# A change to a kernel

A Trainium2 kernel in raw Bass. Each change is traced through the code before it is run; then its result is given, and at the end why.

## The inputs

From the reference program:

~~~python
D_MODEL = 1024
BATCH = 1
SEQ = 512
DEPTH = 1
D_MIX = D_MODEL
C_CONV = D_MIX // 2
C_POOL = D_MIX - C_CONV
CONV_HEADS = 8
CONV_WIDTH = 31
POOL_WINDOWS = (2, 4, 8, 16)
N_POOL_GROUPS = len(POOL_WINDOWS)
POOL_GROUP = C_POOL // N_POOL_GROUPS
D_IN = 2 * C_CONV + C_POOL
D_FF = ((8 * D_MODEL // 3 + 255) // 256) * 256
RMS_EPS = 1e-6
LN_EPS = 1e-5
DEPTH_2 = 2
CHUNK = 64
Q_BLOCK = 128
N_A_LAYERS = DEPTH_2 // 2
N_B_LAYERS = DEPTH_2 - N_A_LAYERS
HEAD_DIM = 64
FOX_HEADS = D_MODEL // HEAD_DIM
DIFF_HEADS = D_MODEL // (2 * HEAD_DIM)
DIFF_V_DIM = 2 * HEAD_DIM
D_FF_2 = 2816
CONV_WIDTH_2 = 3
ROPE_THETA = 10000.0
RMS_EPS_2 = 1e-5
DN_ALPHA = (2 * DEPTH_2) ** 0.25
DN_BETA = (8 * DEPTH_2) ** -0.25
_drawn_inputs = setup_inputs
def setup_inputs(seed=0):
    out = dict(first_inputs(seed))
    for name, value in second_inputs(seed + 1).items():
        if name != "x":
            out[name + "_2"] = value
    return out
def setup_inputs(seed=0):
    import zlib
    import numpy as np
    out = dict(_drawn_inputs(seed))
    spreads = {}
    factors = {'b_in': 5.846, 'ln_b': 5.491, 'b_subln_g_2': 8.0, 'ffn_conv_b_2': 6.331}
    for name, (base, spread) in spreads.items():
        noise = np.random.default_rng([zlib.crc32(name.encode()), seed]).standard_normal(out[name].shape)
        drawn = base * np.exp(spread * noise) if base else spread * noise
        out[name] = __import__('jax').numpy.asarray(drawn.astype(out[name].dtype))
    for name, factor in factors.items():
        out[name] = (out[name] * factor).astype(out[name].dtype)
    return out
~~~

## The kernel

This version passes the check below. Parts that the changes do not touch are left out, as marked.

~~~python
from contextlib import ExitStack, contextmanager
import numpy as np
import concourse.bass as bass
from concourse import mybir
P = 128
S = 512
D = 1024
DT = D // P
QT = S // P
C_CONV = 512
CT = C_CONV // P
TAPS = 31
WINDOWS = (2, 4, 8, 16)
PAD = 16
D_FF = 2816
FT = D_FF // P
HEAD = 64
FOX_HEADS = D // HEAD
# ... lines 19 to 24 left out
UNITS = DT
UNIT = (8, 8, 4, 4)
LN_EXP_SET = 6
# ... lines 28 to 34 left out
AX_X = mybir.AxisListType.X
OPEN = 1
RAW = 2
SLOTS = 4
HALF = S // 2
LAST_DOWN = (3, 3, 8, 8)
assert sum(LAST_DOWN) == FT
STAGES = {}
# ... lines 43 to 47 left out
    STAGES[_name] = (_item, _turn)
# ... lines 49 to 57 left out
NORMS = ["x", "conv", "out", "down0", "out1", "down1", "out2", "down2"]
NORM = [0, 2, 3, 4, 5, 6, 7]
CENTRED = [NORMS.index(x) for x in ("conv", "out1", "down1", "out2", "down2")]
ENDS = ["out", "down0", "out1", "down1", "out2", "down2"]
TAIL = {x: (6, 7) if x[0] == "o" else (7,) for x in ENDS}
TAIL_BASE = {x: sum(len(TAIL[y]) for y in ENDS[:i]) for i, x in enumerate(ENDS)}
SUM_BASE = {x: DT + sum(DT - len(TAIL[y]) for y in ENDS[:i]) for i, x in enumerate(ENDS)}
def stat(n, h=0):
    return n + 1 if n < 2 else 2 * n - 1 + h
def centred_stat(n, h=0):
    i = CENTRED.index(n)
# ... lines 69 to 76 stand in the diff
                  ("g_ffn", 8), ("g_final", 8), ("ln_attn_g_2", 16), ("ln_attn_b_2", 16),
# ... lines 78 to 81 left out
class Nth:
    def __init__(self, base, it=0, per=0):
        if isinstance(it, int):
            base, it, per = base + it * per, 0, 0
        self.base, self.it, self.per = base, it, per
    def __add__(self, k):
        return Nth(self.base + k, self.it, self.per)
    def times(self, m, k=0):
        return Nth(self.base * m + k, self.it, self.per * m)
    def n(self, k=0):
        return self.base + k if isinstance(self.it, int) else self.it * self.per + (self.base + k)
    def slot(self, size):
        assert self.per % size == 0
        return self.base % size
    def round(self, size, k=0):
        if isinstance(self.it, int):
            return self.base // size + k
        assert self.per % size == 0
        return self.it * (self.per // size) + (self.base // size + k)
class Chain:
    def __init__(self, eng, sem):
        self.eng, self.sem, self.count, self.it, self.per = eng, sem, 0, None, 0
    def did(self, ins):
        ins.then_inc(self.sem, 1)
        self.count += 1
    def sync(self, but=0):
        if self.it is None:
            self.eng.wait_ge(self.sem, self.count - but)
        else:
            self.eng.wait_ge(self.sem, self.it * self.per + self.count)
    def link(self, ins):
# ... lines 113 to 125 stand in the diff
        def sb(name, shape, dt=F32, stack=None):
# ... lines 127 to 129 left out
        def sem(name):
            return ctx.enter_context(nc.semaphore(name))
        def sems(name, n):
            return [sem(f"{name}{i}") for i in range(n)]
        xres = sb("xres", [P, DT, S])
        XH = sb("XH", [P, DT, S], F32R)
        XL = sb("XL", [P, DT, S], F32R)
        raw = sb("raw", [P, RAW, DT, P])
        WH = sb("WH", [P, SLOTS, DT, P], F32R)
        WL = sb("WL", [P, SLOTS, DT, P], F32R)
        par = sb("par", [P, 6 * P])
        ones = sb("ones", [P, P])
# ... lines 142 to 144 left out
        work = sb("work", [P, 6, S])
        small = sb("small", [P, 96])
        tmp = [work[:, 0, :], work[:, 1, :]]
        ring = [work[:, i, :] for i in (0, 1, 4, 5)]
        ssum, ssq = work[:, 2, :], work[:, 3, :]
        odd_taps = work[:, 4, :]
        pairs_of = [work[:, i, :].rearrange("p (a s) -> p a s", a=2) for i in (0, 1, 4)]
        squares = [work[:, 5, i * HALF:(i + 1) * HALF] for i in range(2)]
        mean, square, var, rstd = (small[:, 4 * i + 16:4 * i + 20] for i in range(4))
        first = ExitStack()
# ... lines 155 to 174 left out
        HH = sb("HH", [P, FT, S], F32R, stack=ffn)
        HL = sb("HL", [P, FT, S], F32R, stack=ffn)
        act_g = sb("act_g", [P, 2, S], stack=ffn)
        hid = sb("hid", [P, 2, S], stack=ffn)
        ffn.close()
        att = ExitStack()
        VH = sb("VH", [P, 2, S], F32R, stack=att)
        VL = sb("VL", [P, 2, S], F32R, stack=att)
# ... lines 183 to 186 left out
        pmap = sb("pmap", [P, 4, S], stack=att)
# ... lines 188 to 193 left out
        KB = sb("KB", [P, 2, S], F32R, stack=fox)
# ... lines 195 to 202 left out
        vt = work[:, 0, :]
        rot = work[:, 1, :]
        qk = work[:, 2, :]
# ... lines 206 to 211 stand in the diff
        yout = sb("yout", [P, 2 * QT, S], stack=back)
        back.close()
        lam_row = [small[0:1, 40:42], small[0:1, 42:44], small[0:1, 44:45]]
        bank = [pb("bank0"), pb("bank1")]
        sc = [pb("score0"), pb("score1")]
        tb = [pb("turned0"), pb("turned1")]
# ... lines 218 to 223 stand in the diff
        par_in = sem("par_in")
# ... lines 225 to 231 left out
        item_done = sem("item_done")
        bank_read = sems("bank_read", 2)
# ... lines 234 to 237 left out
        dv = sem("dv")
        av = sem("av")
        gv = sem("gv")
# ... lines 241 to 250 stand in the diff
        rstd_ready = sem("rstd_ready")
        shift_ready = sem("shift_ready")
        rstd_wide = sem("rstd_wide")
        mean_wide = sem("mean_wide")
        xn_ready = sem("xn_ready")
# ... lines 256 to 267 left out
        h_hi = sem("h_hi")
        h_lo = sems("h_lo", 2)
        g_act = sem("g_act")
        ff_lin = sems("ff_lin", 2)
        gate_done = sem("gate_done")
        gate_a, gate_b = sem("gate_a"), sem("gate_b")
        bias_ones = sem("bias_ones")
        q_packed, k_packed = sem("q_packed"), sem("k_packed")
        hid_ready = sems("hid_ready", 2)
        roped = sem("roped")
        rot_ready = sem("rot_ready")
        cc_ready = sem("cc_ready")
        v_turned = sem("v_turned")
        v_hi = sem("v_hi")
        qk_hi = sem("qk_hi")
# ... lines 283 to 292 left out
        lam_a, lam_b, lam_c, lam_d = (sem(f"lam_{x}") for x in "abcd")
# ... lines 294 to 299 left out
        def pcol(name, t):
            return par[:, ROWS0[name][0] + t:ROWS0[name][0] + t + 1]
# ... lines 302 to 307 left out
        def ff_par(layer, what, n):
            return par[:, bass.ds(n + ((2 + 2 * layer + what // 2) * P + (what % 2) * 44), 1)]
# ... lines 310 to 317 left out
        def down_part(i):
            t, j = divmod(i, 4)
            sizes = LAST_DOWN if t == DT - 1 else DOWN
# ... lines 321 to 326 stand in the diff
            return (y_copied[1], (n - 3) // 2) if n in (5, 7) else (y_copied[0], min(n, 5 if n == 6 else n) + 1)
# ... lines 328 to 338 left out
        def _(sp):
# ... lines 340 to 414 left out
            def pack_q(u):
# ... lines 416 to 419 left out
                for e in range(2):
# ... lines 421 to 423 left out
                    sp.dma_start(QB[0:HEAD, u % 2, e, :].bitcast(F32), part_h[0][r, :].bitcast(F32)).then_inc(q_packed, 16)
            def pack_k(u):
                turn = STAGES["qkv1"][1] + 4 * u + 1
# ... lines 427 to 444 stand in the diff
                src = a_in[:, :, c * D + u * P:c * D + (u + 1) * P]
                if j < 2:
                    load(g, src)
# ... lines 448 to 458 stand in the diff
# ... lines 459 to 473 left out
        def _(pool):
# ... lines 475 to 502 left out
            def lows_of_halves(m, follower):
                for h in range(2):
                    c = slice(h * HALF, (h + 1) * HALF)
# ... lines 506 to 513 stand in the diff
                        low(Nth(STAGES[follower][0] + 2), UNIT[2] if follower[0] == "q" else DT)
# ... lines 515 to 622 left out
        def _(pe):
            def product(out_, wh, wl, xh, xl, start, stop):
                pe.matmul(out_, wh, xl, start=start, stop=False)
                pe.matmul(out_, wh, xh, start=False, stop=False)
                return pe.matmul(out_, wl, xh, start=False, stop=stop)
            def step(g, b, hi, lo, k0, k, kt, start, stop):
                if k == 0:
                    pe.wait_ge(w_lo, g.times(2).n(1))
# ... lines 631 to 637 stand in the diff
            def item(g, b, hi, lo, k0, kt, start, stop):
                for k in range(kt):
                    step(g, b, hi, lo, k0, k, kt, start, stop)
            def bank_free(u):
                pe.wait_ge(bank_read[u.slot(2)], u.round(2))
            def two_items(name, ready, order=tuple(range(DT))):
                g, u = STAGES[name]
                for k in order:
                    ready(k)
                    for j in range(2):
# ... lines 648 to 651 left out
                        mm = product(bank[(u + j) % 2][:, :], WH[:, s, k, :], WL[:, s, k, :], XH[:, k, :], XL[:, k, :],
# ... lines 653 to 662 stand in the diff
                    whole(name, j, per=DT, x=(hi, lo))
# ... lines 664 to 683 left out
            def stage_in_halves(name, m):
                g, u = STAGES[name]
                for h in range(2):
# ... lines 687 to 694 left out
                    for k in range(DT):
                        pe.wait_ge(x_top, half_tile(m, h, k) + 1)
                        for j in range(2):
# ... lines 698 to 701 left out
                            pe.matmul(bank[(u + j) % 2][:, c], WH[:, s, k, :], XH[:, k, c], start=k == 0, stop=False)
# ... lines 703 to 709 stand in the diff
                    by_low(DT - 1)
# ... lines 711 to 717 stand in the diff
            def down(name, layer):
                m = 1 + ENDS.index(name)
# ... lines 720 to 748 left out
            def over_channels(to, first, x, qs):
                for n, q in enumerate(qs):
                    mm = pe.matmul(to[:, first + n:first + n + 1], x[:, q * P:(q + 1) * P], ones[:, 0:1], start=True, stop=True)
                return mm
            def widen(to, numbers, qs):
                for n, q in enumerate(qs):
# ... lines 755 to 766 stand in the diff
                widen(wide_rstd[h], rstd, qs).then_inc(rstd_wide, 1)
                if n in CENTRED:
# ... lines 769 to 821 left out
            def head_gates():
                pe.wait_ge(wf_split, 2)
                for k in range(DT):
                    mm = product(ob[0][0:FOX_HEADS, :], wf_h[:, k, :], wf_l[:, k, :], XH[:, k, :], XL[:, k, :], k == 0, k == DT - 1)
                mm.then_inc(gate_done, 1)
# ... lines 827 to 837 left out
            def unit_steps_fed(name, m):
                stage_in_halves(name, m)
# ... lines 840 to 848 stand in the diff
                for q in range(QT):
                    mm = pe.transpose(bank[1][:, q * P:(q + 1) * P], vt[:, q * P:(q + 1) * P], ident[:, :])
# ... lines 851 to 896 left out
            def first_unit(u):
                return isinstance(u.it, int) and u.base == 0
# ... lines 899 to 938 left out
            def diff_slot(u):
# ... lines 940 to 945 stand in the diff
# ... lines 946 to 960 left out
            def mean_square(u):
                pe.wait_ge(sub_sq, u.n(1))
                pe.matmul(ob[1][:, :], ones[:, :], osq[:, :], start=True, stop=True).then_inc(sub_var, 1)
# ... lines 964 to 972 stand in the diff
                    weave(out_steps("out2", ready, range(DT - 1)), diff_slot(au), (0,) * 5 + (2,) * 7)
# ... lines 974 to 983 left out
# ... lines 984 to 991 stand in the diff
                    mm = pe.transpose(y_bank[n][:, k * P:(k + 1) * P], xres[:, 4 * half + k, q * P:(q + 1) * P], ident[:, :])
                mm.then_inc(y_turned, 1)
        @block.scalar
        def _(act):
            own = Chain(act, av)
            def high(g, kt=DT):
                s = g.slot(SLOTS)
                act.wait_ge(w_landed[g.slot(RAW)], g.round(RAW, 1) * 16)
                if not (isinstance(g.it, int) and g.base < SLOTS):
                    act.wait_ge(item_done, g.n(1 - SLOTS))
                for ks in halves(kt):
                    act.activation(WH[:, s, ks, :], raw[:, g.slot(RAW), ks, :], ACT.Copy).then_inc(w_hi, 1)
            def warm(func):
                act.activation(small[:, 90:91], small[:, 46:47], func)
            def root(n, h=None):
                qs = slice(0, QT) if h is None else slice(2 * h, 2 * h + 2)
                act.wait_ge(var_ready, stat(n, h or 0))
                act.activation(rstd[:, qs], var[:, qs], ACT.Sqrt).then_inc(rstd_ready, 1)
# ... lines 1010 to 1038 stand in the diff
                squares_of(1)
# ... lines 1040 to 1115 left out
            norm_in_halves(1, "gu0")
            def hidden_hi(it, j, name):
# ... lines 1118 to 1132 stand in the diff
                act.wait_ge(item_done, STAGES["qkv1"][0])
                act.dma_start(wf[:, :, :], a_in[:, :, 3 * D:3 * D + FOX_HEADS]).then_inc(wf_in, 16)
                act.dma_start(small[0:FOX_HEADS, 48:49], A["a_b_f_2"].rearrange("o h -> h o")).then_inc(wf_in, 16)
# ... lines 1136 to 1145 stand in the diff
                act.activation(pmap[:, n % 4, 0:k], sc[c][:, 0:k], ACT.Exp, bias=small[:, n % 4:n % 4 + 1],
                               accum_out=small[:, 4 + n % 4:5 + n % 4]).then_inc(ex[c], 1)
# ... lines 1148 to 1151 left out
            def value_hi(layer, u):
                act.wait_ge(v_turned, u.n(layer * UNITS + 1))
# ... lines 1154 to 1160 stand in the diff
                if j < 3:
                    high(Nth(STAGES[name][0] + j + 3), (UNIT[3:] + UNIT[:3])[j])
            SLOT_OF_ITEM = (4, 8, 10, 12)
            def fox_part(iu, au):
                for sl in range(13):
# ... lines 1166 to 1178 left out
                    if iu is not None and sl in SLOT_OF_ITEM:
                        j = SLOT_OF_ITEM.index(sl)
                        if j < 2:
                            act.wait_ge(item_done, iu.times(4, STAGES["qkv1"][0] + j + 1).n())
                            if au is not None:
                                act.wait_ge((q_packed, k_packed)[j], iu.times(16 * (6, 10)[j]).n())
# ... lines 1185 to 1219 stand in the diff
            def load_rope():
                act.wait_ge(item_done, STAGES["qkv2"][0])
# ... lines 1222 to 1294 left out
        def _(dve):
# ... lines 1296 to 1321 left out
            def moments(n, width, eps, h=None):
# ... lines 1323 to 1327 left out
                if centred:
# ... lines 1329 to 1332 left out
                    own.link(dve.tensor_scalar(var[:, qs], var[:, qs], 0.0, eps, ALU.max, ALU.add))
                else:
# ... lines 1335 to 1341 stand in the diff
                if t == 0:
                    dve.wait_ge(mean_wide, centred_stat(n))
                return dve.tensor_tensor(dst, dst, sc[1][:, :], ALU.subtract)
            def norm_in_halves(name, factor, gain, in_place=False):
# ... lines 1346 to 1348 left out
                def tail_out(h):
                    c = slice(h * HALF, (h + 1) * HALF)
                    for i, t in enumerate(tail):
                        if h:
# ... lines 1353 to 1382 stand in the diff
                    dst = pairs_of[i % 3]
                    if p == 0:
                        dve.wait_ge(rstd_wide, stat(n, h))
                    if not centred:
                        if i >= 3 and not in_place:
                            dve.wait_ge(x_lo, DT + half_tile(m, 0, 2 * (i - 3)) + 2)
                        for j in range(2):
                            t = 2 * p + j
                            x = xres[:, t, c]
# ... lines 1392 to 1427 stand in the diff
            moments(0, D, RMS_EPS)
# ... lines 1429 to 1498 left out
            def residual(name, items_of_tile, factor, gain, in_place=False):
# ... lines 1500 to 1517 left out
                if len(TAIL[name]) == 1:
# ... lines 1519 to 1544 stand in the diff
                dve.tensor_reduce(small[:, n % 4:n % 4 + 1], sc[c][:, 0:(n // 2 + 1) * P], AX_X, ALU.max, negate=True).then_inc(mx[c], 1)
# ... lines 1546 to 1553 left out
            def fox_part(iu, au):
                for sl in range(13):
# ... lines 1556 to 1576 left out
                    if iu is not None and sl in (4, 8):
                        j = sl // 4 - 1
                        dve.wait_ge(qk_hi, iu.times(2, j).n(1))
# ... lines 1580 to 1605 stand in the diff
# ... lines 1606 to 1695 left out
~~~

## The check

Each version is built for the chip and then run in the instruction-level simulator with its race detector on. The run must end, and the outputs must be finite and agree with the reference within bounds. A version can fail by a data race, a semaphore race, a deadlock, NaN or inf, wrong values, a read of memory that it has not written, or a refusal by the build. The simulator fills memory that was never written with NaN and refuses most reads of bytes that still belong to an earlier tile. The race detector takes semaphore waits and drains, with what follows from them, as order. Queue order serves between TensorE's matmuls and transposes, except in the row-tile case below; on another engine it does not order a compute instruction's write after an earlier compute instruction's read, whatever the distance. It also counts as data races, when nothing orders them, two engines on one PSUM bank and 32-partition quadrant, reads included; two matmuls from different row tiles of one tiling mode into one bank and quadrant; and two Pool instructions in which different Q7 cores both read or both write the same 16 partitions, the cores being counted from each operand's start partition. A wait on an engine's compute instruction covers its earlier compute instructions. Most reads of SBUF or PSUM bytes last written under another tensor's name are refused, padding included.

## Change 1, to the kernel above

~~~diff
--- before.py
+++ after.py
@@ -69,8 +69,8 @@
     return 1 if i == 0 else 2 * i + h
 def half_tile(m, h, t):
     return 2 * DT * (m - 1) + DT * h + t
-def half_res(m, h, t):
-    return DT * (m - 3) + DT // 2 * h + t // 2
+def half_shift(m, h, t):
+    return 2 * DT * (m - 3) + DT * h + t
 ROWS0 = {}
 _row = 0
 for _name, _n in (("g_mix", 8), ("b_in", 12), ("b_dw", 4), ("ln_g", 4), ("ln_b", 4), ("s_pool", 4),
@@ -113,13 +113,13 @@
         self.did(ins)
         self.sync()
     @contextmanager
-    def loop(self, times, per):
+    def loop(self, times, per, first=0):
         start = self.count
-        with self.eng.Fori(0, times) as it:
-            self.it, self.per = it, per
+        with self.eng.Fori(first, times) as it:
+            self.it, self.per, self.count = it, per, start - first * per
             yield it
-            assert self.count - start == per, (self.count - start, per)
-        self.count, self.it = start + per * times, None
+            assert self.count - start == per - first * per, (self.count - start, per)
+        self.count, self.it = start + per * (times - first), None
 def two_blocks(nc, A, out):
     ctx = ExitStack()
     with ctx:
@@ -206,6 +206,7 @@
         osb = work[:, 3, :]
         osq = work[:, 4, :]
         CC = work[:, 5, :].bitcast(F32R)
+        gate_z, gate_e, gate_one = (pmap[0:FOX_HEADS, i, :] for i in (1, 2, 3))
         part_h = [work[:, 1 + j, :].bitcast(F32R) for j in range(2)]
         part_l = [work[:, 3 + j, :].bitcast(F32R) for j in range(2)]
         back = ExitStack()
@@ -218,6 +219,7 @@
         ob = [pb("attended0"), pb("attended1")]
         wide_rstd, wide_mean = [sc[0], tb[0]], [sc[1], tb[1]]
         halves_of = [bank, ob]
+        banks = bank + ob
         y_bank = [ob[0], bank[0], bank[1], ob[1], sc[0], sc[1], ob[0], bank[0]]
         x_in = sems("x_in", X_LOADS)
         rows0_in = sem("rows0_in")
@@ -241,10 +243,9 @@
         sum_tiles = sem("sum_tiles")
         plain_sums = sem("plain_sums")
         half_done = sem("half_done")
-        half_read = sem("half_read")
         half_squared = sem("half_squared")
-        half_sums = sem("half_sums")
-        x_top, x_res, x_resv = sem("x_top"), sem("x_res"), sem("x_resv")
+        tail_read = sem("tail_read")
+        x_top, shifted = sem("x_top"), sem("shifted")
         wf_split = sem("wf_split")
         stats_done = sem("stats_done")
         var_ready = sem("var_ready")
@@ -321,6 +322,8 @@
             return sum(sizes[:j]), sizes[j]
         def halves(kt):
             return slice(0, kt - kt // 2), slice(kt - kt // 2, kt)
+        def ff_banks(it, j):
+            return ob if isinstance(it, int) and j == 1 else bank
         def keys_of(x, head, i):
             return x[:, head, i * P:i * P + (i + 1) * KEYS].rearrange("p (j s) -> p j s", s=KEYS)[:, :, 0:P]
         def y_ready(n):
@@ -427,18 +430,21 @@
                 if u:
                     for c in range(2):
                         sp.wait_ge(s_done[c], 4 * u)
-                else:
-                    sp.wait_ge(cc_ready, 2)
-                for e in range(2):
-                    for lo in range(2):
-                        h = 32 * lo + 2 * u + e
-                        sp.dma_start(KB[HEAD + lo:HEAD + lo + 1, e, :].bitcast(F32), CC[h:h + 1, :].bitcast(F32)).then_inc(k_packed, 16)
                 sp.wait_ge(bank_read[1], turn // 2 + 1)
                 for e in range(2):
                     r = slice(HEAD * e, HEAD * e + HEAD)
                     sp.dma_start(KX[0:HEAD, e, :].bitcast(F32), part_l[1][r, :].bitcast(F32)).then_inc(k_packed, 16)
                     sp.dma_start(KX[HEAD:P, e, :].bitcast(F32), part_h[1][r, :].bitcast(F32)).then_inc(k_packed, 16)
                     sp.dma_start(KB[0:HEAD, e, :].bitcast(F32), part_h[1][r, :].bitcast(F32)).then_inc(k_packed, 16)
+                if u:
+                    pack_bias(u)
+            def pack_bias(u):
+                if u == 0:
+                    sp.wait_ge(cc_ready, 2)
+                for e in range(2):
+                    for lo in range(2):
+                        h = 32 * lo + 2 * u + e
+                        sp.dma_start(KB[HEAD + lo:HEAD + lo + 1, e, :].bitcast(F32), CC[h:h + 1, :].bitcast(F32)).then_inc(k_packed, 16)
             def fox_load(u, j):
                 g = Nth(STAGES["qkv1"][0] + 4 * u + j)
                 c = j if j < 2 else 2
@@ -448,11 +454,13 @@
                 else:
                     load(g, src[:, 4 * (j - 2):4 * (j - 1), :], 4)
             for n in range(4 * UNITS + 8):
-                u, j = divmod(n - 5, 4)
+                u, j = divmod(n - 4, 4)
                 if 0 <= u < UNITS and j == 0:
                     pack_q(u)
                 if 0 <= u < UNITS and j == 1:
                     pack_k(u)
+                if n == 6:
+                    pack_bias(0)
                 if n < 4 * UNITS:
                     fox_load(*divmod(n, 4))
                 else:
@@ -506,8 +514,6 @@
                     for t in range(DT):
                         i = DT * h + t
                         pool.wait_ge(x_top, half_tile(m, h, t) + 1)
-                        if m >= 3:
-                            pool.wait_ge((x_res, x_resv)[t % 2], half_res(m, h, t) + 1)
                         src = pairs_of[i // 2 % 3][:, i % 2, :] if m == 1 else xres[:, t, c]
                         pool.tensor_tensor(XL[:, t, c], src, XH[:, t, c].bitcast(F32), ALU.subtract).then_inc(x_lo, 1)
                     if h == 0:
@@ -631,7 +637,7 @@
                 if k == kt - kt // 2:
                     pe.wait_ge(w_lo, g.times(2).n(2))
                 s = g.slot(SLOTS)
-                mm = product(bank[b][:, :], WH[:, s, k, :], WL[:, s, k, :], hi[:, k0 + k, :], lo[:, k0 + k, :],
+                mm = product(banks[b][:, :], WH[:, s, k, :], WL[:, s, k, :], hi[:, k0 + k, :], lo[:, k0 + k, :],
                              start and k == 0, stop and k == kt - 1)
                 if k == kt - 1:
                     mm.then_inc(item_done, 1)
@@ -653,10 +659,11 @@
                                      k == order[0], k == order[-1])
                         if k == order[-1]:
                             mm.then_inc(item_done, 1)
-            def whole(name, j, it=0, per=4, x=(XH, XL)):
+            def whole(name, j, it=0, per=4, x=(XH, XL), apart=False):
                 u = Nth(STAGES[name][1] + j, it, per)
-                bank_free(u)
-                item(Nth(STAGES[name][0] + j, it, per), u.slot(2), *x, 0, DT, True, True)
+                if not apart:
+                    bank_free(u)
+                item(Nth(STAGES[name][0] + j, it, per), u.slot(2) + 2 * apart, *x, 0, DT, True, True)
             def stage(name, hi=XH, lo=XL):
                 m = 1 + ENDS.index(name)
                 for j in range(2, DT - 2):
@@ -703,7 +710,7 @@
                             pe.matmul(bank[(u + j) % 2][:, c], WL[:, s, k, :], XH[:, k, c], start=False, stop=False)
                         if k:
                             by_low(k - 1)
-                        if h == 0 and k == 1:
+                        if h == 0 and k == 2:
                             half_stats(m, 1)
                         if h == 0 and k == 4:
                             half_widen(m, 1)
@@ -711,7 +718,7 @@
             def gate_and_up(name, m):
                 stage_in_halves(name, m)
                 for j in range(2, 4):
-                    whole(name, j)
+                    whole(name, j, apart=True)
                 with pe.Fori(1, FT // 2) as it:
                     for j in range(4):
                         whole(name, j, it)
@@ -755,12 +762,25 @@
                     mm = pe.transpose(to[:, n * P:(n + 1) * P], numbers[:, q:q + 1].broadcast_to([P, P]), ident[:, :])
                 return mm
             def half_stats(m, h):
-                n, qs = NORM[m], (2 * h, 2 * h + 1)
+                name, n = ENDS[m - 1], NORM[m]
+                tail = TAIL[name]
+                def sums(first, whole_sum, tail_part):
+                    for i, q in enumerate((2 * h, 2 * h + 1)):
+                        to = wide_rstd[h][:, first + i:first + i + 1]
+                        pe.matmul(to, whole_sum[:, q * P:(q + 1) * P], ones[:, 0:1], start=True, stop=False)
+                        for j, t in enumerate(tail):
+                            mm = pe.matmul(to, tail_part(j, t, q, i), ones[:, 0:1], start=False, stop=j == len(tail) - 1)
+                    return mm
+                pe.wait_ge(sum_tiles, SUM_BASE[name] + DT - len(tail))
                 if n in CENTRED:
-                    pe.wait_ge(plain_sums, centred_stat(n, h))
-                    over_channels(wide_rstd[h], 2, ssum, qs)
-                pe.wait_ge(half_sums, 2 * (m - 1) + h + 1)
-                over_channels(wide_rstd[h], 0, ssq, qs).then_inc(stats_done, 1)
+                    if h:
+                        pe.wait_ge(tail_read, TAIL_BASE[name] + len(tail))
+                    else:
+                        for t in tail:
+                            pe.wait_ge(bank_read[t % 2], (STAGES[name][1] + t) // 2 + 1)
+                    sums(2, ssum, lambda j, t, q, i: xres[:, t, q * P:(q + 1) * P])
+                pe.wait_ge(half_squared, 2 * TAIL_BASE[name] + len(tail) * (h + 1))
+                sums(0, ssq, lambda j, t, q, i: squares[j][:, i * P:(i + 1) * P]).then_inc(stats_done, 1)
             def half_widen(m, h):
                 n, qs = NORM[m], (2 * h, 2 * h + 1)
                 pe.wait_ge(rstd_ready, stat(n, h))
@@ -840,9 +860,8 @@
                 if name == "qkv1":
                     head_gates()
                 turn0, item0 = STAGES[name][1], STAGES[name][0]
-                bank_free(Nth(turn0 + 2))
                 for k in range(DT):
-                    step(Nth(item0 + 2 + k // 4), 0, XH, XL, k - k % 4, k % 4, 4, k < 4, k >= 4)
+                    step(Nth(item0 + 2 + k // 4), 3, XH, XL, k - k % 4, k % 4, 4, k < 4, k >= 4)
             def turn_v(name, u):
                 pe.wait_ge(bank_read[0], u.times(4, STAGES[name][1] + 2).round(2, 1))
                 bank_free(u.times(4, STAGES[name][1] + 3))
@@ -940,6 +959,11 @@
                 slot = u.slot(2)
                 first = 4 * UNITS
                 def work_of(sl):
+                    if sl == 1 and first_unit(u):
+                        pe.wait_ge(lam_a, 1)
+                        pe.matmul(tb[0][:, 0:1], ones[0:1, :], lam_row[2], start=True, stop=True).then_inc(lam_b, 1)
+                    if sl == 3 and first_unit(u):
+                        pe.wait_ge(lam_d, 1)
                     if sl == 1:
                         turn_v("qkv2", u)
                     if sl == 2 and not (isinstance(u.it, int) and u.base == 0):
@@ -964,9 +988,6 @@
             def diff_part(iu, au):
                 if au is None:
                     unit_steps_fed("qkv2", 4)
-                    pe.wait_ge(lam_a, 1)
-                    pe.matmul(tb[0][:, 0:1], ones[0:1, :], lam_row[2], start=True, stop=True).then_inc(lam_b, 1)
-                    pe.wait_ge(lam_d, 1)
                 elif iu is None:
                     def ready(k):
                         pe.wait_ge(sub_lo, k + 1 + OPEN)
@@ -984,8 +1005,7 @@
             half_widen(6, 1)
             for n in range(2 * QT):
                 q, half = divmod(n, 2)
-                for ready in (x_res, x_resv):
-                    pe.wait_ge(ready, half_res(6, q // 2, 4 * half + 3) + 1)
+                pe.wait_ge(xn_ready, DT + half_tile(6, q // 2, 4 * half + 3) + 1)
                 if n >= 6:
                     pe.wait_ge(*y_ready(n - 6))
                 for k in range(4):
@@ -1010,29 +1030,36 @@
             def norm_in_halves(m, follower=None, gain=None, tail_done=lambda: None, copies=lambda h: None):
                 name, n = ENDS[m - 1], NORM[m]
                 def squares_of(h):
+                    tail = TAIL[name]
                     if h:
-                        act.wait_ge(half_sums, 2 * (m - 1) + 1)
-                    for i, t in enumerate(TAIL[name]):
+                        act.wait_ge(stats_done, stat(n, 0))
+                    for i, t in enumerate(tail):
                         if h:
-                            act.wait_ge(half_read, TAIL_BASE[name] + i + 1)
+                            act.wait_ge(tail_read, TAIL_BASE[name] + i + 1)
                         else:
                             act.wait_ge(bank_read[t % 2], (STAGES[name][1] + t) // 2 + 1)
                         act.activation(squares[i], xres[:, t, h * HALF:(h + 1) * HALF], ACT.Square).then_inc(half_squared, 1)
+                def shifts(h, p):
+                    i = DT // 2 * h + p
+                    if p == 0:
+                        act.wait_ge(mean_wide, centred_stat(n, h))
+                    if i >= 3:
+                        act.wait_ge(xn_ready, DT + half_tile(m, 0, 2 * (i - 3)) + 2)
+                    for t in (2 * p, 2 * p + 1):
+                        at_t = t + (DT if m > 4 else 0)
+                        act.activation(pairs_of[i % 3][:, t % 2, :], wide_mean[h][:, 0:HALF], ACT.Identity,
+                                       bias=pcol(f"ln_{gain}_b_2", at_t), scale=pcol(f"ln_{gain}_g_2", at_t)).then_inc(shifted, 1)
                 def pair(h, p):
                     c = slice(h * HALF, (h + 1) * HALF)
+                    if n in CENTRED:
+                        shifts(h, p)
+                    if not follower:
+                        return
                     for t in (2 * p, 2 * p + 1):
                         i = DT * h + t
                         act.wait_ge(xn_ready, DT + half_tile(m, h, t) + 1)
-                        ringed = pairs_of[i // 2 % 3][:, i % 2, :]
-                        if m < 3:
-                            src = ringed if m == 1 else xres[:, t, c]
-                            act.activation(XH[:, t, c], src, ACT.Copy).then_inc(x_top, 1)
-                            continue
-                        g, b = (pcol(f"ln_{gain}_{x}_2", (DT if m > 4 else 0) + t) for x in "gb")
-                        if follower:
-                            act.activation(XH[:, t, c], ringed, ACT.Identity, bias=b, scale=g).then_inc(x_top, 1)
-                        if t % 2 == 0:
-                            act.activation(xres[:, t, c], ringed, ACT.Identity, bias=b, scale=g).then_inc(x_res, 1)
+                        src = pairs_of[i // 2 % 3][:, i % 2, :] if m == 1 else xres[:, t, c]
+                        act.activation(XH[:, t, c], src, ACT.Copy).then_inc(x_top, 1)
                 squares_of(0)
                 root(n, 0)
                 pair(0, 0)
@@ -1118,15 +1145,19 @@
                 act.wait_ge(bank_read[1], Nth(STAGES[name][1] + 2 * j + 1, it, 4).round(2, 1))
                 act.activation(HH[:, bass.ds(it * 2 + j, 1), :], hid[:, j:j + 1, :], ACT.Copy).then_inc(h_hi, 1)
             warm(ACT.Silu)
-            with act.Fori(0, FT // 2) as it:
+            def gate_hidden(it, j):
+                g = Nth(STAGES["gu0"][0] + 2 * j, it, 4)
+                act.wait_ge(item_done, g.n(1))
+                act.wait_ge(bank_read[1], Nth(STAGES["gu0"][1] + 2 * j + 1, it, 4).round(2, -1))
+                act.activation(act_g[:, j, :], ff_banks(it, j)[0][:, :], ACT.Silu).then_inc(bank_read[0], 1)
+                high(g + 3)
+                hidden_hi(it, j, "gu0")
+                high(g + 4)
+            for j in range(2):
+                gate_hidden(0, j)
+            with act.Fori(1, FT // 2) as it:
                 for j in range(2):
-                    g = Nth(STAGES["gu0"][0] + 2 * j, it, 4)
-                    act.wait_ge(item_done, g.n(1))
-                    act.wait_ge(bank_read[1], Nth(STAGES["gu0"][1] + 2 * j + 1, it, 4).round(2, -1))
-                    act.activation(act_g[:, j, :], bank[0][:, :], ACT.Silu).then_inc(bank_read[0], 1)
-                    high(g + 3)
-                    hidden_hi(it, j, "gu0")
-                    high(g + 4)
+                    gate_hidden(it, j)
             highs_of_down("down0")
             warm(ACT.Sqrt)
             def load_gates():
@@ -1136,10 +1167,13 @@
             norm_in_halves(2, "qkv1", tail_done=load_gates)
             act.wait_ge(wf_in, 32)
             act.activation(wf_h[:, :, :], wf[:, :, :], ACT.Copy).then_inc(wf_split, 1)
-            act.wait_ge(gate_a, 1)
-            act.activation(tmp[1][0:FOX_HEADS, :], tmp[1][0:FOX_HEADS, :], ACT.Exp).then_inc(gate_b, 1)
-            act.wait_ge(gate_b, 1)
-            act.activation(tmp[1][0:FOX_HEADS, :], tmp[1][0:FOX_HEADS, :], ACT.Ln, bias=1.0).then_inc(gate_b, 1)
+            def head_gates():
+                act.wait_ge(gate_a, 1)
+                act.activation(gate_e, gate_e, ACT.Exp).then_inc(gate_b, 1)
+                act.wait_ge(gate_b, 1)
+                act.activation(gate_e, gate_e, ACT.Ln, bias=1.0).then_inc(gate_b, 1)
+            act.add_instruction(mybir.InstLoadActFuncSet(name=nc.get_next_instruction_name(), act_func_set_id=LN_EXP_SET,
+                                                         engine=mybir.EngineType.Activation, ins=[], outs=[]))
             def exps(n, used):
                 c, k = n % 2, (n // 2 + 1) * P
                 act.wait_ge(mx[c], used.n(1))
@@ -1154,7 +1188,8 @@
                 act.activation(VH[:, u.slot(2), :], bank[1][:, :], ACT.Copy).then_inc(v_hi, 1)
             def value_out(name, iu):
                 act.wait_ge(item_done, iu.times(4, STAGES[name][0] + 4).n())
-                act.activation(vt[:, :], bank[0][:, :], ACT.Copy).then_inc(bank_read[0], 1)
+                src = ob[1] if isinstance(iu.it, int) and iu.base == 0 else bank[0]
+                act.activation(vt[:, :], src[:, :], ACT.Copy).then_inc(bank_read[0], 1)
             def unit_high(name, iu, j):
                 high(iu.times(4, STAGES[name][0] + j + 2), (UNIT[2:] + UNIT[:2])[j])
             def first_high(name, j):
@@ -1185,35 +1220,40 @@
                             act.activation(part_h[j], bank[j][:, :], ACT.Copy,
                                            scale=1.0 if j else HEAD ** -0.5).then_inc(qk_hi, 1)
                         if j == 3:
+                            if au is None:
+                                head_gates()
                             value_out("qkv1", iu)
                         if au is None:
                             first_high("qkv1", j)
                         else:
                             unit_high("qkv1", iu, j)
-            act.wait_ge(cc_ready, 2)
             weave_units(act.Fori, fox_part)
             highs("out1")
             warm(ACT.Sqrt)
             norm_in_halves(3, "gu1", "attn")
             def conv_hidden(name, layer):
                 warm(ACT.Silu)
-                with act.Fori(0, FT // 2) as it:
+                def hidden(it, j):
+                    g = Nth(STAGES[name][0] + 2 * j, it, 4)
+                    for side, dst in ((0, act_g), (1, hid)):
+                        act.wait_ge(item_done, g.n(1 + side))
+                        if side == 0:
+                            act.wait_ge(hid_ready[j], Nth(FT * (layer - 1) + j, it, 2).round(2) + OPEN)
+                        else:
+                            act.wait_ge(h_lo[j], Nth(FT * layer + j, it, 2).round(2) + OPEN)
+                        n = it * 2 + (j + FT * side)
+                        act.activation(dst[:, j, :], ff_banks(it, j)[side][:, :], ACT.Identity, bias=ff_par(layer - 1, 3, n),
+                                       scale=ff_par(layer - 1, 2, n)).then_inc(ff_lin[side], 1)
+                        high(g + side + 3)
+                    act.wait_ge(bank_read[0], Nth(STAGES[name][1] + 2 * j, it, 4).round(2, 1))
+                    act.activation(act_g[:, j, :], act_g[:, j, :], ACT.Silu).then_inc(g_act, 1)
+                    act.wait_ge(hid_ready[j], Nth(FT * (layer - 1) + j, it, 2).round(2, 1) + OPEN)
+                    act.activation(HH[:, bass.ds(it * 2 + j, 1), :], hid[:, j:j + 1, :], ACT.Copy).then_inc(h_hi, 1)
+                for j in range(2):
+                    hidden(0, j)
+                with act.Fori(1, FT // 2) as it:
                     for j in range(2):
-                        g = Nth(STAGES[name][0] + 2 * j, it, 4)
-                        for side, dst in ((0, act_g), (1, hid)):
-                            act.wait_ge(item_done, g.n(1 + side))
-                            if side == 0:
-                                act.wait_ge(hid_ready[j], Nth(FT * (layer - 1) + j, it, 2).round(2) + OPEN)
-                            else:
-                                act.wait_ge(h_lo[j], Nth(FT * layer + j, it, 2).round(2) + OPEN)
-                            n = it * 2 + (j + FT * side)
-                            act.activation(dst[:, j, :], bank[side][:, :], ACT.Identity, bias=ff_par(layer - 1, 3, n),
-                                           scale=ff_par(layer - 1, 2, n)).then_inc(ff_lin[side], 1)
-                            high(g + side + 3)
-                        act.wait_ge(bank_read[0], Nth(STAGES[name][1] + 2 * j, it, 4).round(2, 1))
-                        act.activation(act_g[:, j, :], act_g[:, j, :], ACT.Silu).then_inc(g_act, 1)
-                        act.wait_ge(hid_ready[j], Nth(FT * (layer - 1) + j, it, 2).round(2, 1) + OPEN)
-                        act.activation(HH[:, bass.ds(it * 2 + j, 1), :], hid[:, j:j + 1, :], ACT.Copy).then_inc(h_hi, 1)
+                        hidden(it, j)
             conv_hidden("gu1", 1)
             highs_of_down("down1")
             warm(ACT.Sqrt)
@@ -1335,7 +1375,10 @@
                     own.link(dve.tensor_scalar(var[:, qs], w[:, 0:at_sums], 1.0 / width, eps, ALU.mult, ALU.add))
                 dve.reciprocal(var[:, qs], var[:, qs]).then_inc(var_ready, 1)
                 dve.wait_ge(rstd_ready, count)
-                if centred:
+                if centred and h is not None:
+                    dve.scalar_tensor_tensor(out=mean[:, qs], in0=mean[:, qs], scalar=-1.0, in1=rstd[:, qs],
+                                             op0=ALU.mult, op1=ALU.mult).then_inc(shift_ready, 1)
+                elif centred:
                     dve.tensor_tensor(mean[:, qs], mean[:, qs], rstd[:, qs], ALU.mult).then_inc(shift_ready, 1)
             def centre(n, t, x, dst):
                 own.link(dve.tensor_tensor(dst, x, sc[0][:, :], ALU.mult))
@@ -1353,30 +1396,9 @@
                             dve.wait_ge(item_done, STAGES[name][0] + (DT if len(tail) == 2 else 4 * DT) - len(tail) + i + 1)
                         else:
                             dve.wait_ge(half_done, TAIL_BASE[name] + i + 1)
-                        ins = dve.scalar_tensor_tensor(out=xres[:, t, c], in0=xres[:, t, c], scalar=factor,
-                                                       in1=halves_of[h][t % 2][:, 0:HALF], op0=ALU.mult, op1=ALU.add)
-                        if h:
-                            ins.then_inc(half_read, 1)
-                            dve.wait_ge(half_read, TAIL_BASE[name] + i + 1)
-                        else:
-                            ins.then_inc(bank_read[t % 2], 1)
-                            dve.wait_ge(bank_read[t % 2], (STAGES[name][1] + t) // 2 + 1)
-                        if centred:
-                            ins = dve.tensor_tensor(ssum[:, c], ssum[:, c], xres[:, t, c], ALU.add)
-                            if i == len(tail) - 1:
-                                ins.then_inc(plain_sums, 1)
-                            else:
-                                own.link(ins)
-                def tail_squares(h):
-                    c = slice(h * HALF, (h + 1) * HALF)
-                    dve.wait_ge(sum_tiles, SUM_BASE[name] + DT - len(tail))
-                    for i in range(len(tail)):
-                        dve.wait_ge(half_squared, 2 * TAIL_BASE[name] + len(tail) * h + i + 1)
-                        ins = dve.tensor_tensor(ssq[:, c], ssq[:, c], squares[i], ALU.add)
-                        if i == len(tail) - 1:
-                            ins.then_inc(half_sums, 1)
-                        else:
-                            own.link(ins)
+                        dve.scalar_tensor_tensor(out=xres[:, t, c], in0=xres[:, t, c], scalar=factor,
+                                                 in1=halves_of[h][t % 2][:, 0:HALF], op0=ALU.mult,
+                                                 op1=ALU.add).then_inc(tail_read if h else bank_read[t % 2], 1)
                 def pair(h, p):
                     c = slice(h * HALF, (h + 1) * HALF)
                     i = DT // 2 * h + p
@@ -1392,36 +1414,26 @@
                             dve.scalar_tensor_tensor(out=x if in_place else dst[:, j, :], in0=x, scalar=pcol(gain, t),
                                                      in1=wide_rstd[h][:, 0:HALF], op0=ALU.mult, op1=ALU.mult).then_inc(xn_ready, 1)
                         return
-                    if i >= 3:
-                        if m == 6:
-                            dve.wait_ge(x_res, half_res(m, 0, 2 * (i - 3)) + 1)
-                        else:
-                            dve.wait_ge(x_top, half_tile(m, 0, 2 * (i - 3)) + 2)
-                        dve.wait_ge(x_resv, half_res(m, 0, 2 * (i - 3)) + 1)
-                    def wide(bank_of):
-                        return bank_of[h][:, 0:HALF].unsqueeze(1).broadcast_to([P, 2, HALF])
-                    own.link(dve.tensor_tensor(dst, xres[:, 2 * p:2 * p + 2, c], wide(wide_rstd), ALU.mult))
-                    if p == 0:
-                        dve.wait_ge(mean_wide, centred_stat(n, h))
-                    dve.tensor_tensor(dst, dst, wide(wide_mean), ALU.subtract).then_inc(xn_ready, 2)
-                    dve.wait_ge(xn_ready, DT + half_tile(m, h, 2 * p) + 2)
-                    t = 2 * p + 1
-                    g, b = (pcol(f"ln_{gain}_{x}_2", (DT if m > 4 else 0) + t) for x in "gb")
-                    dve.tensor_scalar(xres[:, t, c], dst[:, 1, :], g, b, ALU.mult, ALU.add).then_inc(x_resv, 1)
+                    x = xres[:, 2 * p:2 * p + 2, c]
+                    own.link(dve.tensor_tensor(x, x, wide_rstd[h][:, 0:HALF].unsqueeze(1).broadcast_to([P, 2, HALF]), ALU.mult))
+                    for j in range(2):
+                        t = 2 * p + j
+                        dve.wait_ge(shifted, half_shift(m, h, t) + 1)
+                        dve.scalar_tensor_tensor(out=xres[:, t, c], in0=xres[:, t, c],
+                                                 scalar=pcol(f"ln_{gain}_g_2", t + (DT if m > 4 else 0)), in1=dst[:, j, :],
+                                                 op0=ALU.mult, op1=ALU.add).then_inc(xn_ready, 1)
                 eps = LN_EPS if centred else RMS_EPS
                 tail_out(0)
-                tail_squares(0)
                 moments(n, D, eps, 0)
                 pair(0, 0)
                 tail_out(1)
                 pair(0, 1)
-                tail_squares(1)
                 pair(0, 2)
                 moments(n, D, eps, 1)
                 pair(0, 3)
                 for p in range(DT // 2):
                     pair(1, p)
-                if m < 6:
+                if m % 2:
                     clear_sums()
             def counted(per):
                 return lambda first, times: own.loop(times, per)
@@ -1519,26 +1531,30 @@
                     tile(DT // 2 - 1, 0)
                 norm_in_halves(name, factor, gain, in_place)
             residual("out", 1, 1.0, "g_ffn")
-            with dve.Fori(0, FT // 2) as it:
+            def gate_hidden(it, j):
+                g, u = Nth(STAGES["gu0"][0] + 2 * j + 1, it, 4), Nth(STAGES["gu0"][1] + 2 * j, it, 4)
+                dve.wait_ge(item_done, g.n(1))
+                dve.wait_ge(bank_read[0], u.round(2, 1))
+                dve.wait_ge(h_lo[j], Nth(j, it, 2).round(2) + OPEN)
+                dve.tensor_tensor(hid[:, j, :], ff_banks(it, j)[1][:, :], act_g[:, j, :], ALU.mult).then_inc(bank_read[1], 1)
+            for j in range(2):
+                gate_hidden(0, j)
+            with dve.Fori(1, FT // 2) as it:
                 for j in range(2):
-                    g, u = Nth(STAGES["gu0"][0] + 2 * j + 1, it, 4), Nth(STAGES["gu0"][1] + 2 * j, it, 4)
-                    dve.wait_ge(item_done, g.n(1))
-                    dve.wait_ge(bank_read[0], u.round(2, 1))
-                    dve.wait_ge(h_lo[j], Nth(j, it, 2).round(2) + OPEN)
-                    dve.tensor_tensor(hid[:, j, :], bank[1][:, :], act_g[:, j, :], ALU.mult).then_inc(bank_read[1], 1)
+                    gate_hidden(it, j)
             residual("down0", len(DOWN), 1.0, "g_final", True)
-            dve.wait_ge(gate_done, 1)
-            z, e = tmp[0][0:FOX_HEADS, :], tmp[1][0:FOX_HEADS, :]
-            own.link(dve.tensor_scalar(z, ob[0][0:FOX_HEADS, :], small[0:FOX_HEADS, 48:49], None, ALU.add))
-            dve.scalar_tensor_tensor(out=e, in0=z, scalar=-1.0, in1=z, op0=ALU.mult, op1=ALU.min).then_inc(gate_a, 1)
-            own.link(dve.tensor_scalar(z, z, 0.0, None, ALU.min))
-            dve.wait_ge(gate_b, 2)
-            own.link(dve.tensor_tensor(e, e, z, ALU.subtract))
-            own.link(dve.memset(osq[0:FOX_HEADS, :], 1.0))
-            own.link(dve.tensor_tensor_scan(z, osq[0:FOX_HEADS, :], e, 0.0, ALU.mult, ALU.add))
-            dve.tensor_copy(CC[0:FOX_HEADS, :], z).then_inc(cc_ready, 1)
-            dve.wait_ge(cc_ready, 1)
-            dve.tensor_tensor(CC[32:32 + FOX_HEADS, :], z, CC[0:FOX_HEADS, :].bitcast(F32), ALU.subtract).then_inc(cc_ready, 1)
+            def head_gates():
+                dve.wait_ge(gate_done, 1)
+                own.link(dve.tensor_scalar(gate_z, ob[0][0:FOX_HEADS, :], small[0:FOX_HEADS, 48:49], None, ALU.add))
+                dve.scalar_tensor_tensor(out=gate_e, in0=gate_z, scalar=-1.0, in1=gate_z, op0=ALU.mult, op1=ALU.min).then_inc(gate_a, 1)
+                own.did(dve.memset(gate_one, 1.0))
+                own.link(dve.tensor_scalar(gate_z, gate_z, 0.0, None, ALU.min))
+                dve.wait_ge(gate_b, 2)
+                own.link(dve.tensor_tensor(gate_e, gate_e, gate_z, ALU.subtract))
+                own.link(dve.tensor_tensor_scan(gate_z, gate_one, gate_e, 0.0, ALU.mult, ALU.add))
+                dve.tensor_copy(CC[0:FOX_HEADS, :], gate_z).then_inc(cc_ready, 1)
+                dve.wait_ge(cc_ready, 1)
+                dve.tensor_tensor(CC[32:32 + FOX_HEADS, :], gate_z, CC[0:FOX_HEADS, :].bitcast(F32), ALU.subtract).then_inc(cc_ready, 1)
             def row_max(n, used):
                 c = n % 2
                 dve.wait_ge(s_done[c], used.n(1))
@@ -1580,26 +1596,32 @@
                         dve.scalar_tensor_tensor(out=part_l[j], in0=bank[j][:, :], scalar=1.0 if j else HEAD ** -0.5,
                                                  in1=part_h[j].bitcast(F32), op0=ALU.mult,
                                                  op1=ALU.subtract).then_inc(bank_read[j], 1)
-            dve.wait_ge(cc_ready, 2)
+                if au is None:
+                    head_gates()
             weave_units(counted(16), fox_part)
             clear_sums()
             residual("out1", 1, ALPHA, "attn")
             def conv_hidden(name, layer):
-                with own.loop(FT // 2, 4) as it:
+                def hidden(it, j):
+                    h = Nth(FT * (layer - 1) + j, it, 2)
+                    for side, dst in ((0, act_g), (1, hid)):
+                        n = it * 2 + (j + FT * side)
+                        src = ff_banks(it, j)[side]
+                        dve.wait_ge(ff_lin[side], h.n(1))
+                        own.link(dve.scalar_tensor_tensor(
+                            out=dst[:, j, 1:], in0=src[:, 0:S - 1], scalar=ff_par(layer - 1, 1, n),
+                            in1=dst[:, j, 1:], op0=ALU.mult, op1=ALU.add))
+                        dve.scalar_tensor_tensor(
+                            out=dst[:, j, 2:], in0=src[:, 0:S - 2], scalar=ff_par(layer - 1, 0, n),
+                            in1=dst[:, j, 2:], op0=ALU.mult, op1=ALU.add).then_inc(bank_read[side], 1)
+                    dve.wait_ge(bank_read[1], Nth(STAGES[name][1] + 2 * j + 1, it, 4).round(2, 1))
+                    dve.wait_ge(g_act, h.n(1))
+                    dve.tensor_tensor(hid[:, j, :], hid[:, j, :], act_g[:, j, :], ALU.mult).then_inc(hid_ready[j], 1)
+                for j in range(2):
+                    hidden(0, j)
+                with own.loop(FT // 2, 4, 1) as it:
                     for j in range(2):
-                        for side, dst in ((0, act_g), (1, hid)):
-                            n = it * 2 + (j + FT * side)
-                            h = Nth(FT * (layer - 1) + j, it, 2)
-                            dve.wait_ge(ff_lin[side], h.n(1))
-                            own.link(dve.scalar_tensor_tensor(
-                                out=dst[:, j, 1:], in0=bank[side][:, 0:S - 1], scalar=ff_par(layer - 1, 1, n),
-                                in1=dst[:, j, 1:], op0=ALU.mult, op1=ALU.add))
-                            dve.scalar_tensor_tensor(
-                                out=dst[:, j, 2:], in0=bank[side][:, 0:S - 2], scalar=ff_par(layer - 1, 0, n),
-                                in1=dst[:, j, 2:], op0=ALU.mult, op1=ALU.add).then_inc(bank_read[side], 1)
-                        dve.wait_ge(bank_read[1], Nth(STAGES[name][1] + 2 * j + 1, it, 4).round(2, 1))
-                        dve.wait_ge(g_act, h.n(1))
-                        dve.tensor_tensor(hid[:, j, :], hid[:, j, :], act_g[:, j, :], ALU.mult).then_inc(hid_ready[j], 1)
+                        hidden(it, j)
             conv_hidden("gu1", 1)
             residual("down1", len(DOWN), ALPHA, "ffn")
             dve.wait_ge(rope_in, 32)
~~~

### Trace

1. Hunks in order.
 - `half_res` becomes `half_shift`. `Chain.loop` gains `first`.
 - `gate_z, gate_e, gate_one` are rows 0-15 of `pmap` slots 1-3. `banks = bank + ob`.
 - Semaphores `half_read, half_sums, x_res, x_resv` go; `tail_read, shifted` come. `ff_banks` is added.
 - SP: `pack_bias` is split from `pack_k`, and packing moves one load earlier.
 - Pool: the `x_res` waits go.
 - PE: `apart` items use `ob`; `half_stats` adds the tail on the PE and moves to k == 2; the first V goes to `ob[1]`; lambda moves into the slots; the last transposes wait on `xn_ready`.
 - ACT: `shifts`, one `pair` copy, peeled feed-forward trips, `head_gates` in unit 0, a table load.
 - DVE: negative mean, in-place pairs, no tail sums, clears only at odd m, peeled trips, gates in `fox_part`.

2. `Chain.loop(11, 4, 1)`: two peeled `hidden` calls make four links, so `start` = c+4 and `self.count` = c. At it = 1, the first link waits for 4 + c + 1 = start + 1, which is correct. The assertion compares 0 with 4 - 4 = 0. The end count is start + 40, matching ten trips. Default `first=0` is as before.

3. Feed-forward, trip 0. Items 2 and 3 go to `banks[2]`, `banks[3]` with no `bank_free`. Who last read `ob`? DVE `tail_out(1)`, before `pair(0,1)` in DVE order. PE has waited every h = 1 `x_top`, which waits on later `xn_ready`, so that read is covered. ACT and DVE read `ff_banks(0, 1)` = `ob`. At it = 1, j = 0, the PE waits `bank_read[0]` >= (base+4)/2, which counts items 0 and 2. Side 0 and side 1 increments stay on one engine each per stage. With `it` = 0, `Nth` folds to a plain base; `g + 3` and `round` give the old trip 0 numbers. Closed.

4. `half_stats`. Column i gets `start=True` from `ssum` or `ssq`, then the tail parts with `start=False`. The next column's start clears the bank's bits but not the data (the Trainium skill's PSUM page), and the previous column's group is already finished. Closed.
 Waits: `sum_tiles` covers non-tail tiles. For centred h = 0, `bank_read[t % 2]` >= (turn+t)//2+1; for h = 1, `tail_read` >= TAIL_BASE + len. `half_squared` >= 2*TAIL_BASE + len*(h+1) matches ACT's increments: out (len 2) gives 2, then 4; down0 starts at 2*2 and gives 5, 6.
 `squares` is reused for h = 1 only after `act.wait_ge(stats_done, stat(n, 0))`, after the PE read.

5. DVE links removed with the tail sums. Does `pair(0,3)` read tiles 6 and 7 written without a link? `moments` waits on `stats_done`; the PE waited on DVE's `bank_read`, or on ACT which did. The h = 1 case goes through `tail_read` likewise. The PE and ACT reads of `xres` tails finish before the same `stats_done`, so the in-place write in `pair` is ordered after them.

6. Arithmetic. `mean` becomes -mean*rstd and is widened; ACT makes -mean*rstd*g + b; DVE makes (x*rstd)*g plus that. This equals the old result. `own.link` orders the pair multiply before the two `scalar_tensor_tensor`. Each multiply has one PSUM input, which is legal.

7. Ring of `shifts`. i = 0..2 use work 0, 1, 4, after `mean_wide`, which follows the PE's `sum_tiles` wait, so the residual ring is consumed. i = 3 waits `xn_ready` >= DT + half_tile(m,0,0) + 2: both tiles of pair 0 done. i = 7 waits for tiles 8 and 9 of the flat count. `shifted` at m = 3 runs 1..16, at m = 4 starts at 17; `half_shift(4,0,0)+1` = 17. Closed.

8. Is there a cycle between ACT and DVE? DVE `pair(0,p)` needs ACT `shifts(0,p)`. ACT does `squares_of(0)`, `root(n,0)`, `pair(0,0)`, `squares_of(1)`. The last needs `tail_out(1)`, which DVE runs after `pair(0,0)`. DVE `moments(1)` comes after `pair(0,2)`, so ACT must do `pair(0,2)` before `root(n,1)`; those ACT lines are left out. PE `half_stats(m,1)` at k = 2 follows x_top of tile 2, which needs ACT past `squares_of(1)` and `pair(0,1)`; both are reachable. No cycle appears in printed lines.

9. Banks in the norm: ACT reads sc1/tb1 while DVE reads sc0/tb0, so banks differ. At m = 6, `y_bank[5]` = sc1 is written after h = 1 `xn_ready`, beyond ACT's h = 0 reads. `y_bank[0]` = ob0 waits h = 0 tile 3, after `tail_out(1)`. The m = 6 count increments once per tile in order.

10. Pool reads `xres` after `x_top`, which ACT raised after `xn_ready`: ordered. Clears: m = 2 is followed by attention writes to work 2 and 3 and then the printed `clear_sums()` after `weave_units`. The matching clear after the second attention is left out; attention would already have overwritten an earlier one.

11. Forget gates. The PE raises `gate_done` after `wf_split`, in `ob[0]`; V goes to `ob[1]`, a different bank. DVE reaches `head_gates` after slots 4 and 8; ACT waits `gate_a` at slot 12, after both its `qk_hi`. DVE then waits `gate_b` 2. No cycle.
 Does `pmap` alias feed-forward memory? Its last users precede the PE's `gate_done`. `gate_one` is written by `own.did`, and the next `own.link` waits for it.
 Removed `cc_ready` waits: `exps` slot 1 overwrites `gate_z` only after `mx`, a later DVE instruction, so it is covered.

12. SP order. n = 4: `pack_q(0)`, load 4; n = 5: `pack_k(0)`, load 5; n = 6: `pack_bias(0)` waits `cc_ready` 2, then load 6. ACT before the gates needs items 3, 4, 5 (`first_high` j = 0, 1, 2), all issued by then. Item 4's load needs DVE slot 4; item 5's needs DVE slot 8; ACT has raised `qk_hi` for each first. Unit 1: `high(8)` at j = 2 needs `pack_q(1)`, and `high(9)` at slot 12 needs `pack_k(1)` with `s_done` 4, which follows unit 0's scores. `k_packed` stays at 160 per unit.

13. V of unit 0. `value_out` reads `ob[1]` when `iu.base == 0`. Dropping `bank_free` removes an order between DVE's `bank_read[0]` for q and ACT's for V. In the fox stage `gate_a` restores it. In the qkv2 stage ACT's rope steps lie between; those lines are left out, though `roped` and `qk_hi` suggest a DVE-to-ACT handshake. AV into `ob` follows `turn_v`, which waits for the V read.

14. Lambda. The PE matmul into tb0 moves to slot 1 of unit 0, and the `lam_d` wait to slot 3. The work under the printed `sl == 2` condition is skipped for the first unit. The DVE position of its `lam_b` wait and the first turn into tb0 are left out; nothing printed contradicts slots 1 and 3.

15. Weighing: every printed wait closes. The riskiest new access is the in-place `xres` write against the PE's tail read, closed by `moments` waiting on `stats_done`. Residual risk lies in unprinted lambda, rope and ACT root order. The forecast is that the version passes.

Verdict before the run: it passes the check (chance of passing: 66 in 100).

### Result

The version passed the check. It also gave the right result on a Trainium2 chip.

## Why change 1 passed

A near version failed with a data race:

~~~text
RaceCondition: Single-core race (core 0)
WRITE(work) without proper synchronization with prior op WRITE(work) which is DVE instruction #279, but this WRITE is only synchronized with DVE instructions through #278.
Prior Instruction I-10430 : DVE Memset out=[dt.float32@work_set+1024:[[3072, 128], [1, 512]]] mode=Const constant=0  update:S[dv]++1
Current Instruction I-8232 : ACT Activation wait:S[item_done]>=98 out=[dt.float32r@work_set+1024:[[3072, 128], [1, 512]]] in=[dt.float32@bank1_set:[[512, 128], [1, 512]], 0, 1, 0] func=ActivationFunctionType.Copy  update:S[qk_hi]++1
~~~

From that version to this one:

~~~diff
--- before.py
+++ after.py
@@ -437,4 +437,7 @@
                     sp.dma_start(KX[HEAD:P, e, :].bitcast(F32), part_h[1][r, :].bitcast(F32)).then_inc(k_packed, 16)
                     sp.dma_start(KB[0:HEAD, e, :].bitcast(F32), part_h[1][r, :].bitcast(F32)).then_inc(k_packed, 16)
+                if u:
+                    pack_bias(u)
+            def pack_bias(u):
                 if u == 0:
                     sp.wait_ge(cc_ready, 2)
@@ -457,4 +460,6 @@
                 if 0 <= u < UNITS and j == 1:
                     pack_k(u)
+                if n == 6:
+                    pack_bias(0)
                 if n < 4 * UNITS:
                     fox_load(*divmod(n, 4))
@@ -1429,5 +1434,5 @@
                 for p in range(DT // 2):
                     pair(1, p)
-                if m < 6:
+                if m % 2:
                     clear_sums()
             def counted(per):
~~~

The easiest place to break is the reuse of `work` between the end of a norm and the first attention unit. In the near version `clear_sums()` ran under `if m < 6:`, so also at m = 2, just before the qkv1 units. The message shows the result: a DVE `Memset` of `work` slot 2 (`work_set+1024`, 512 columns; `ssum` is `work[:, 2, :]`) and an ACT `Copy` from `bank1`, updating `qk_hi`, into the same bytes, which are `part_h[1] = work[:, 1 + j, :]` at j = 1. The ACT instruction waits on `item_done`, and the message finds it ordered only after DVE instructions through #278; the memset is #279.

Earlier the gate code stood before the units on DVE and ACT, and ACT's `gate_a` and `cc_ready` waits, both on DVE instructions after the memset, covered it. The change moves the gates into unit 0, after `qk_hi`, and removes ACT's `cc_ready` wait, so that cover is gone.

`if m % 2:` keeps the clear at m = 1, 3 and 5 and drops it at m = 2 and 4, the norms before attention. For the first attention the printed `clear_sums()` after `weave_units(counted(16), fox_part)` zeroes the sums before `residual("out1", ...)`.

The other difference, `pack_bias(0)` delayed to n == 6, lets SP issue load 5, as well as load 4, before it waits on `cc_ready`; no message shows what the earlier placement did (not run alone).

The trace in hindsight. The forecast was right. Step 10 holds the deciding place but only asks whether the sums are zero; it never tests a clear against ACT's `part_h[1]` write, the race in the message. Its "attention would already have overwritten an earlier one" gives no ordering. Step 12 traces the `pack_bias(0)` placement and its order agrees with the code.

Step 8 rested on left-out ACT lines, step 13 on left-out rope lines ("suggest"), step 14 on left-out lambda lines, and step 10 on the clear after the second attention. The pass settles those doubts for the simulator, and the chip run gave the right result.

To carry over. When a block whose waits ordered one engine behind another is moved later, check each earlier write on that engine into a shared buffer, clears included, against the other engine's first write there.
